# Reordered opening of the hybrid gated block: loads over two queues, row statistics partly on VectorE, earlier T4 difference, S4 weight split moved to the large-tile pool

A Trainium2 kernel in Tile, reviewed for correctness before it was run.

## The reference

~~~python
import jax, jax.numpy as jnp
from jax import lax
import numpy as np
D_MODEL = 1024
BATCH = 1
SEQ = 1024
DEPTH = 1
CHUNK = 64
WIDTH_A = D_MODEL
A_GROUPS = 8
A_GROUP_DIM = WIDTH_A // A_GROUPS
SPATIAL_CHUNK = 128
WIDTH_B = D_MODEL
B_GROUPS = 8
CONV_WIDTH = 3
SEG_WIDTHS = [WIDTH_A, WIDTH_A, WIDTH_A,
              WIDTH_B, WIDTH_B, WIDTH_B, WIDTH_B,
              D_MODEL, D_MODEL]
PROJ_WIDTH = int(sum(SEG_WIDTHS))
SPLIT_POINTS = [int(v) for v in np.cumsum(SEG_WIDTHS)[:-1]]
EPS = 1e-6
kernel_name = "hybrid_gmlp_shortconv_gated_block"
def rmsnorm(x, g):
    xf = x.astype(jnp.float32)
    r = lax.rsqrt(jnp.mean(xf * xf, axis=-1, keepdims=True) + EPS)
    return (xf * r).astype(x.dtype) * g
def spatial_gating(u, v, v_norm_g, w_spatial, b_spatial):
    bsz, seq, _ = v.shape
    n_chunks = seq // SPATIAL_CHUNK
    u = jax.nn.gelu(u, approximate=False)
    v = rmsnorm(jax.nn.gelu(v, approximate=False), v_norm_g)
    v = v.reshape(bsz, n_chunks, SPATIAL_CHUNK, A_GROUPS, A_GROUP_DIM)
    tril = jnp.tril(jnp.ones((SPATIAL_CHUNK, SPATIAL_CHUNK), dtype=bool))
    w_s = jnp.where(tril[None], w_spatial, jnp.zeros((), w_spatial.dtype))
    mixed = jnp.einsum('gts,bnsgc->bntgc', w_s, v) + b_spatial.T[None, None, :, :, None]
    return u * mixed.reshape(bsz, seq, WIDTH_A)
def short_gated_conv(x_b, c_b, b_b, conv_w):
    seq = x_b.shape[1]
    hc = c_b * x_b
    padded = jnp.pad(hc, ((0, 0), (CONV_WIDTH - 1, 0), (0, 0)))
    conv = padded[:, 0:seq, :] * conv_w[0]
    for k in range(1, CONV_WIDTH):
        conv = conv + padded[:, k:k + seq, :] * conv_w[k]
    return b_b * conv
def setup_inputs(seed: int = 0) -> dict:
    key = jax.random.key(seed)
    ks = jax.random.split(key, 11)
    x = jax.random.normal(ks[0], (BATCH, SEQ, D_MODEL), jnp.float32)
    norm_g = 1.0 + 0.02 * jax.random.normal(ks[1], (DEPTH, D_MODEL), jnp.float32)
    w_in = jax.random.normal(ks[2], (DEPTH, D_MODEL, PROJ_WIDTH), jnp.float32) * D_MODEL ** -0.5
    v_norm_g = 1.0 + 0.02 * jax.random.normal(ks[3], (DEPTH, WIDTH_A), jnp.float32)
    w_spatial = jax.random.normal(ks[4], (DEPTH, A_GROUPS, SPATIAL_CHUNK, SPATIAL_CHUNK), jnp.float32) * (0.5 * SPATIAL_CHUNK ** -0.5)
    b_spatial = 1.0 + 0.02 * jax.random.normal(ks[5], (DEPTH, A_GROUPS, SPATIAL_CHUNK), jnp.float32)
    conv_w = jax.random.normal(ks[6], (DEPTH, CONV_WIDTH, WIDTH_B), jnp.float32) * CONV_WIDTH ** -0.5
    w_branch_a = jax.random.normal(ks[7], (DEPTH, WIDTH_A, D_MODEL), jnp.float32) * WIDTH_A ** -0.5
    w_branch_b = jax.random.normal(ks[8], (DEPTH, WIDTH_B, D_MODEL), jnp.float32) * WIDTH_B ** -0.5
    w_out = jax.random.normal(ks[9], (DEPTH, D_MODEL, D_MODEL), jnp.float32) * D_MODEL ** -0.5
    final_norm_g = 1.0 + 0.02 * jax.random.normal(ks[10], (D_MODEL,), jnp.float32)
    return {"x": x, "norm_g": norm_g, "w_in": w_in, "v_norm_g": v_norm_g,
            "w_spatial": w_spatial, "b_spatial": b_spatial, "conv_w": conv_w,
            "w_branch_a": w_branch_a, "w_branch_b": w_branch_b, "w_out": w_out,
            "final_norm_g": final_norm_g}
def reference(x, norm_g, w_in, v_norm_g, w_spatial, b_spatial, conv_w,
              w_branch_a, w_branch_b, w_out, final_norm_g):
    for layer in range(DEPTH):
        h = rmsnorm(x, norm_g[layer])
        proj = jnp.einsum('bsd,de->bse', h, w_in[layer])
        u_a, v_a, z_a, x_b, c_b, b_b, z_b, g_a, g_b = jnp.split(proj, SPLIT_POINTS, axis=-1)
        y_a = spatial_gating(u_a, v_a, v_norm_g[layer], w_spatial[layer], b_spatial[layer]) * jax.nn.silu(z_a)
        y_b = short_gated_conv(x_b, c_b, b_b, conv_w[layer]) * jax.nn.silu(z_b)
        ya_d = jnp.einsum('bse,ed->bsd', y_a, w_branch_a[layer])
        yb_d = jnp.einsum('bse,ed->bsd', y_b, w_branch_b[layer])
        merged = jax.nn.sigmoid(g_a) * ya_d + jax.nn.sigmoid(g_b) * yb_d
        x = x + jnp.einsum('bsd,de->bse', merged, w_out[layer])
    return rmsnorm(x, final_norm_g)
_drawn_inputs = setup_inputs
def setup_inputs(seed=0):
    import zlib
    import numpy as np
    out = dict(_drawn_inputs(seed))
    spreads = {}
    factors = {'norm_g': 3.816, 'v_norm_g': 8.0, 'b_spatial': 8.0, 'final_norm_g': 2.922}
    for name, (base, spread) in spreads.items():
        noise = np.random.default_rng([zlib.crc32(name.encode()), seed]).standard_normal(out[name].shape)
        drawn = base * np.exp(spread * noise) if base else spread * noise
        out[name] = __import__('jax').numpy.asarray(drawn.astype(out[name].dtype))
    for name, factor in factors.items():
        out[name] = (out[name] * factor).astype(out[name].dtype)
    return out
~~~

## The kernel before

This version passed the check below.

~~~python
from contextlib import ExitStack
import concourse.bass as bass
import concourse.tile as tile
from concourse import mybir
from concourse.masks import make_identity
from concourse._compat import with_exitstack
F32 = mybir.dt.float32
F32R = mybir.dt.float32r
BF16 = mybir.dt.bfloat16
AF = mybir.ActivationFunctionType
ALU = mybir.AluOpType
P = 128
EPS = 1e-6
@with_exitstack
def hybrid_block(ctx: ExitStack, tc: tile.TileContext, x, x_t, columns, w_in, w_spatial_t,
                 b_spatial, w_branch_a, w_branch_b, w_out, final_norm_g, out):
    nc = tc.nc
    _, S, D = x.shape
    KT = D // P
    NT = S // P
    G = KT
    NH = 512
    HP = KT // 2
    ET = mybir.EngineType
    const = ctx.enter_context(tc.tile_pool(name="const", bufs=1))
    small = ctx.enter_context(tc.tile_pool(name="small", bufs=3))
    tp = ctx.enter_context(tc.tile_pool(name="tp", bufs=20))
    pp = ctx.enter_context(tc.tile_pool(name="pp", bufs=10))
    rp = ctx.enter_context(tc.tile_pool(name="rp", bufs=2))
    ps = ctx.enter_context(tc.tile_pool(name="ps", bufs=8, space=bass.MemoryType.PSUM))
    dp = ctx.enter_context(tc.tile_pool(name="dp", bufs=1, space=bass.MemoryType.DRAM))
    def big(name, dt=F32):
        return tp.tile([P, 2 * D], dt, tag="t", name=name)
    def page(name, dt=F32):
        return pp.tile([P, D], dt, tag="p", name=name)
    def rawt(name):
        return rp.tile([P, 2 * D], F32, tag="r", name=name)
    def psum(name):
        return ps.tile([P, NH], F32, tag="ps", name=name)
    def dram(name, shape):
        return dp.tile(shape, F32, name=name)
    halves = [slice(h * NH, (h + 1) * NH) for h in range(2)]
    ident = const.tile([P, P], F32, name="ident")
    make_identity(nc, ident)
    mhalf = const.tile([P, 1], F32, name="mhalf")
    nc.gpsimd.memset(mhalf, -0.5)
    def rsqrt_mean(sums, name, r=None):
        t = EPS
        for n, ss in enumerate(sums):
            u = small.tile([P, 1], F32, tag=f"rs{n}", name=f"{name}{n}")
            nc.gpsimd.tensor_scalar(u, ss, 1.0 / D, t, ALU.mult, ALU.add)
            t = u
        if r is None:
            r = small.tile([P, 1], F32, tag="rsr", name=name + "r")
        nc.gpsimd.tensor_tensor(r, t, mhalf, ALU.pow)
        return r
    def split(hi, lo, src):
        nc.scalar.copy(hi, src)
        nc.vector.tensor_tensor(lo, src, hi.bitcast(F32), ALU.subtract)
    PASSES = ((0, 0), (1, 0), (0, 1))
    def mm(acc, a, b, start, stop, check=True):
        for n, (i, j) in enumerate(PASSES):
            nc.tensor.matmul(acc, a[i], b[j], start=start and n == 0, stop=stop and n == 2,
                             skip_group_check=not check)
    def block4(t):
        return t.rearrange("p (k t) -> p k t", k=HP)
    wv = w_in[0]
    BLOCKS = ["B11", "B21", "B22", "T1", "T2", "T4", "T3"]
    T, raw_h = {}, {}
    def tiles(t):
        return t.rearrange("p k (i t) -> p k i t", t=P)
    def part(n, m, i0, i1, k0=0, k1=HP):
        if (n, m) not in T:
            T[n, m] = block4(big(f"{n}_{m}", F32R))
            T[n] = [T.get((n, q)) for q in range(2)]
        src, hi = raw_h[n][:, k0:k1, i0:i1], tiles(T[n, 0])[:, k0:k1, i0:i1]
        if m == 0:
            nc.scalar.copy(hi, src)
        else:
            tt(tiles(T[n, 1])[:, k0:k1, i0:i1], src, hi.bitcast(F32), ALU.subtract)
    def by_tiles(n, m=(0, 1)):
        for i in (0, 2):
            for q in m:
                part(n, q, i, i + 2)
    def by_channels(n, m=(0, 1)):
        for k in (0, 2):
            for q in m:
                part(n, q, 0, HP, k, k + 2)
    tt = nc.vector.tensor_tensor
    v_d = dram("v_d", [S, D])
    vss = const.tile([P, 2 * NT], F32, name="vss")
    rv = const.tile([P, NT], F32, name="rv")
    def v_out(i, h, pv):
        vt = page(f"v{h}_{i}")[:, :NH]
        nc.scalar.activation(vt, pv, AF.Gelu)
        sq = small.tile([P, NH], BF16, tag="junk", name=f"vsq{h}_{i}", bufs=1)
        nc.scalar.activation(sq, vt, AF.Square, accum_out=vss[:, 2 * i + h:2 * i + h + 1])
        nc.sync.dma_start(v_d[i * P:(i + 1) * P, halves[h]], vt)
    cols = const.tile([P, 5 * G], F32, name="cols")
    cwT, g_col = cols[:, :4 * G], cols[:, 4 * G:]
    rx = const.tile([P, NT], F32, name="rx")
    with tc.manual_schedule(engines={ET.SP, ET.PE, ET.Activation, ET.DVE, ET.Pool}):
        x2 = [big(f"x{n}") for n in range(HP)]
        xs = [x2[i // 2][:, (i % 2) * D:(i % 2 + 1) * D] for i in range(NT)]
        for n, th, kh in (("B11", 0, 0), ("B21", 0, 1), ("T1", 1, 0), ("B22", 1, 1)):
            raw_h[n] = big(f"{n}_raw").rearrange("p (i k t) -> p k i t", i=HP, k=HP)
        def load_x(i):
            nc.sync.dma_start(xs[i], x[0, i * P:(i + 1) * P, :])
        def load_t(n, i0, i1):
            th, kh = {"B11": (0, 0), "B21": (0, 1), "T1": (1, 0), "B22": (1, 1)}[n]
            nc.sync.dma_start(raw_h[n].rearrange("p k i t -> p i k t")[:, i0:i1], x_t[:, th, kh, i0:i1])
        w_raw = {"A11": block4(rawt("wv_A11")), "A12": block4(rawt("wv_A12"))}
        def v_rows(n, j):
            kh, h = {"A11": (0, 0), "A12": (1, 0), "A21": (0, 1), "A22": (1, 1)}[n]
            rows = wv[(kh * HP + 2 * j) * P:(kh * HP + 2 * j + 2) * P, D + h * NH:D + (h + 1) * NH]
            nc.sync.dma_start(w_raw[n][:, 2 * j:2 * j + 2, :], rows.rearrange("(j p) e -> p j e", p=P))
        for cs in halves:
            nc.sync.dma_start(xs[0][:, cs], x[0, :P, cs])
        nc.sync.dma_start(cols, columns)
        load_t("B11", 0, 1)
        v_rows("A11", 0)
        for cs in halves:
            nc.sync.dma_start(xs[1][:, cs], x[0, P:2 * P, cs])
        v_rows("A11", 1)
        load_t("B11", 1, 2)
        load_x(2)
        load_t("B11", 2, 3)
        load_x(3)
        load_t("B11", 3, 4)
        load_t("B21", 0, 2)
        load_t("B21", 2, 4)
        for j in range(2):
            v_rows("A12", j)
        load_x(4)
        load_x(5)
        load_t("T1", 0, 2)
        for n in ("A21", "A22"):
            w_raw[n] = block4(big(f"wv_{n}"))
        for j in range(2):
            for n in ("A21", "A22"):
                v_rows(n, j)
        load_t("B22", 0, 2)
        load_x(6)
        load_x(7)
        load_t("T1", 2, 4)
        load_t("B22", 2, 4)
        warm = psum("warm")
        for _ in range(18):
            nc.tensor.transpose(warm[:, :P], ident, ident)
        rbc = [psum(f"rbc{h}").rearrange("p (i t) -> p i t", t=P) for h in range(2)]
        def square_x(i, parts=(slice(0, D),)):
            ss = [small.tile([P, 1], F32, tag=f"ss{n}", name=f"ss{i}{n}") for n in range(len(parts))]
            for n, cs in enumerate(parts):
                sq = small.tile([P, D], BF16, tag="junk", name=f"sq{i}{n}", bufs=1)[:, cs]
                nc.scalar.activation(sq, xs[i][:, cs], AF.Square, accum_out=ss[n])
            rsqrt_mean(ss, f"rx{i}", rx[:, i:i + 1])
        def spread(i):
            nc.tensor.matmul(rbc[i // HP][:, i % HP], rx[:, i:i + 1].to_broadcast([P, P]), ident, start=True, stop=True)
        def norm(n, i0, i1):
            th, kh = {"B11": (0, 0), "B21": (0, 1), "T1": (1, 0), "B22": (1, 1)}[n]
            for k in range(HP):
                o = raw_h[n][:, k, i0:i1]
                g = g_col[:, kh * HP + k:kh * HP + k + 1]
                nc.vector.scalar_tensor_tensor(o, o, g, rbc[th][:, i0:i1], ALU.mult, ALU.mult)
        def v_mm(bank, w, t, m, start=True):
            for k in range(HP):
                mm(bank, [h[:, k, m * P:(m + 1) * P] for h in T[t]], w[k], start and k == 0, k == HP - 1, start)
        def v_exact(bank, w, t, m, k0=0, k1=HP):
            for k in range(k0, k1):
                nc.tensor.matmul(bank, raw_h[t][:, k, m], w[:, k], start=k == 0, stop=k == HP - 1)
        def v_hi(n, j):
            hi, lo = (page(f"wv{n}{j}_{m}", F32R).rearrange("p (j e) -> p j e", j=2) for m in ("hi", "lo"))
            nc.scalar.copy(hi, w_raw[n][:, 2 * j:2 * j + 2, :])
            return hi, lo
        def v_lo(n, j, hi, lo):
            tt(lo, w_raw[n][:, 2 * j:2 * j + 2, :], hi.bitcast(F32), ALU.subtract)
            return [(hi[:, k, :], lo[:, k, :]) for k in range(2)]
        def v_parts(n):
            return [w for j in range(2) for w in v_lo(n, j, *v_hi(n, j))]
        def v_sum(o, a, b, op=ALU.subtract):
            for js in (slice(0, 2), slice(2, 4)):
                tt(w_raw[o][:, js], w_raw[a][:, js], w_raw[b][:, js], op)
        vx, vz, ve, vq = [], [], [], {}
        def snap(q, m, bank):
            if q not in vq:
                vq[q] = block4(big("v" + q))
            nc.scalar.copy(vq[q][:, m, :], bank)
        def p1(m, k0=0, k1=HP):
            if k0 == 0:
                vx.append(psum(f"vx{m}"))
            v_exact(vx[m], w_raw["A11"], "B11", m, k0, k1)
        def p2(m):
            vz.append(psum(f"vz{m}"))
            v_mm(vz[m], w2, "B21", m)
        def p5(m):
            ve.append(psum(f"ve{m}"))
            v_exact(ve[m], w_raw["S1"], "T1", m)
        def diff(o, a, b, i0, i1):
            for i in range(i0, i1, 2):
                tt(raw_h[o][:, :, i:i + 2], raw_h[a][:, :, i:i + 2], raw_h[b][:, :, i:i + 2], ALU.subtract)
        square_x(0, halves)
        spread(0)
        norm("B11", 0, 1)
        square_x(1, halves)
        p1(0, 0, 2)
        spread(1)
        norm("B11", 1, 2)
        p1(0, 2)
        square_x(2)
        p1(1, 0, 2)
        spread(2)
        norm("B11", 2, 3)
        square_x(3)
        p1(1, 2)
        snap("C11", 0, vx[0])
        p1(2, 0, 1)
        spread(3)
        norm("B21", 0, 2)
        norm("B11", 3, 4)
        p1(2, 1)
        part("B21", 0, 0, 2)
        norm("B21", 2, 4)
        part("B21", 1, 0, 2)
        w2 = [v_hi("A12", 0)]
        part("B21", 0, 2, 4)
        p1(3)
        w2.append(v_hi("A12", 1))
        w2 = [w for j in range(2) for w in v_lo("A12", j, *w2[j])]
        part("B21", 1, 2, 4)
        for m in (1, 2):
            snap("C11", m, vx[m])
        square_x(4)
        square_x(5)
        vz.append(psum("vz0"))
        for n, (i, j) in enumerate(PASSES):
            for k in range(HP):
                nc.tensor.matmul(vz[0], T["B21"][i][:, k, :P], w2[k][j], start=n + k == 0, stop=(n, k) == (2, HP - 1))
        snap("C11", 3, vx[3])
        spread(4)
        spread(5)
        norm("T1", 0, 2)
        diff("T1", "T1", "B11", 0, 2)
        by_tiles("B11", [0])
        snap("P2", 0, vz[0])
        p2(1)
        w_raw["S1"], w_raw["S3"], w_raw["S4"] = w_raw["A22"], w_raw["A21"], w_raw["A12"]
        w_raw["S2"] = block4(big("wv_S2"))
        v_sum("S1", "A21", "A22", ALU.add)
        square_x(6)
        square_x(7)
        p2(2)
        snap("P2", 1, vz[1])
        v_sum("S2", "S1", "A11")
        norm("B22", 0, 2)
        raw_h["T2"] = big("T2_raw").rearrange("p (i k t) -> p k i t", i=HP, k=HP)
        diff("T2", "B22", "T1", 0, 2)
        p2(3)
        p5(0)
        spread(6)
        spread(7)
        snap("P2", 2, vz[2])
        part("T1", 0, 0, 2)
        part("T2", 0, 0, 2)
        norm("T1", 2, 4)
        diff("T1", "T1", "B11", 2, 4)
        snap("P2", 3, vz[3])
        ws2 = [v_hi("S2", j) for j in range(2)]
        p5(1)
        norm("B22", 2, 4)
        diff("T2", "B22", "T1", 2, 4)
        part("T2", 0, 2, 4)
        part("T2", 1, 0, 2)
        part("T1", 0, 2, 4)
        p5(2)
        ws2 = [w for j in range(2) for w in v_lo("S2", j, *ws2[j])]
        part("T2", 1, 2, 4)
        p5(3)
        v_sum("S3", "A11", "A21")
        ws3 = [v_hi("S3", j) for j in range(2)]
        raw_h["T3"] = big("T3_raw").rearrange("p (i k t) -> p k i t", i=HP, k=HP)
        diff("T3", "T2", "B11", 0, 4)
        by_tiles("T3")
        ws3 = [w for j in range(2) for w in v_lo("S3", j, *ws3[j])]
        for h in range(2):
            ms = slice(2 * h, 2 * h + 2)
            tt(vq["C11"][:, ms], vq["P2"][:, ms], vq["C11"][:, ms], ALU.add)
        v_sum("S4", "A12", "S2")
    def tt_halves(out_, a, b, op):
        for js in (slice(0, 2), slice(2, 4)):
            tt(out_[:, js, :], a[:, js, :], b[:, js, :], op)
    for m in range(HP):
        v_out(m, 0, vq["C11"][:, m, :])
    def h_parts(n):
        by_channels(n)
    def weights(w, c0, name, early=False):
        raw = rawt(name + "_raw").rearrange("p (b k e) -> p b k e", b=2, k=KT)
        for b in range(2):
            nc.sync.dma_start(raw[:, b], w[:, c0 + b * NH:c0 + b * NH + P].rearrange("(k p) e -> p k e", p=P))
        def parts(n, src):
            if early:
                t = big(f"{name}_{n}", F32R).rearrange("p (m k e) -> p m k e", m=2, k=KT)
                hi, lo = t[:, 0], t[:, 1]
            else:
                hi, lo = (page(f"{name}_{n}{m}", F32R).rearrange("p (k e) -> p k e", k=KT) for m in ("hi", "lo"))
            split(hi, lo, src)
            return [[t[:, kh * HP:(kh + 1) * HP, :] for t in (hi, lo)] for kh in range(2)]
        w_ = {}
        w_["A11"], w_["A12"] = parts("a", raw[:, 0])
        a22 = page(name + "_a22", F32R).rearrange("p (b k e) -> p b k e", b=2, k=HP)
        split(a22[:, 0], a22[:, 1], raw[:, 1, HP:])
        w_["A22"] = [a22[:, 0], a22[:, 1]]
        tt = nc.vector.tensor_tensor
        s2, s4, s3, s1 = raw[:, 0, :HP], raw[:, 0, HP:], raw[:, 1, :HP], raw[:, 1, HP:]
        tt(s1, s3, s1, ALU.add)
        tt(s3, s2, s3, ALU.subtract)
        tt(s2, s1, s2, ALU.subtract)
        tt(s4, s4, s2, ALU.subtract)
        w_["S3"], w_["S1"] = parts("sh", raw[:, 1])
        w_["S2"], w_["S4"] = parts("sg", raw[:, 0])
        return w_
    def v_prep(p):
        sub = ALU.subtract
        if p == "P6":
            return ws2
        if p == "P7":
            return ws3
        if p == "P3":
            h_parts("B22")
            return v_parts("S4")
        for j in range(2):
            v_rows("A22", j)
        raw_h["T4"] = raw_h["B21"]
        diff("T4", "B21", "T2", 0, 4)
        h_parts("T4")
        return v_parts("A22")
    def v_norms(i):
        rsqrt_mean([vss[:, 2 * i + h:2 * i + h + 1] for h in range(2)], f"rv{i}", rv[:, i:i + 1])
    seq = [("P5", "T1"), ("P6", "T2"), ("P7", "T3"), ("P3", "B22"), ("P4", "T4")]
    wp = None
    for n, (p, t) in enumerate(seq):
        wn = v_prep(seq[n + 1][0]) if n + 1 < len(seq) else None
        q = {"P5": "C22", "P6": "C12", "P7": "C22", "P3": "C12"}.get(p)
        if q and q not in vq:
            vq[q] = block4(big("v" + q))
        if p == "P4":
            first_w = weights(wv, 4 * D, "pbc0", True)
            by_channels("B11", [1])
            by_channels("T1", [1])
        for m in range(HP):
            bank = (ve if p in ("P5", "P3") else vx)[m]
            if p != "P5":
                v_mm(bank, wp, t, m, False)
            if p in ("P5", "P6"):
                nc.scalar.copy(vq[q][:, m, :], bank)
            elif p == "P4":
                v_out(m, 1, bank)
                v_norms(m)
            else:
                o = vq[q][:, m, :]
                tt(o, bank, o, ALU.add)
                v_out(m + HP, int(p == "P7"), o)
                if p == "P3":
                    v_norms(m + HP)
        wp = wn
    def product(bank, a, b, start, check=True):
        for k in range(HP):
            mm(bank, [t[:, k, :] for t in a], [t[:, k, :] for t in b], start and k == 0, k == HP - 1, check)
    def step(w, c0, T, name, w_=None):
        w_ = w_ or weights(w, c0, name)
        C = big(name).rearrange("p (b t) -> p b t", b=2)
        lo, hi = halves
        px, pe, pz = psum(name + "_x"), psum(name + "_e"), psum(name + "_z")
        add = lambda o, a: nc.vector.tensor_tensor(o, a, o, ALU.add)
        product(px, w_["A11"], T["B11"], True)
        nc.scalar.copy(C[:, 0, lo], px)
        product(pe, w_["S1"], T["T1"], True)
        nc.scalar.copy(C[:, 1, hi], pe)
        product(px, w_["S2"], T["T2"], False, False)
        nc.scalar.copy(C[:, 0, hi], px)
        product(pz, w_["A12"], T["B21"], True)
        add(C[:, 0, lo], pz)
        product(px, w_["S3"], T["T3"], False, False)
        add(C[:, 1, hi], px)
        product(pe, w_["S4"], T["B22"], False, False)
        add(C[:, 0, hi], pe)
        product(px, w_["A22"], T["T4"], False, False)
        return C, px
    def activate(C, px, fn):
        nc.scalar.activation(C[:, 1, halves[0]], px, fn)
        nc.scalar.activation(C[:, 1, halves[1]], C[:, 1, halves[1]], fn)
        nc.scalar.activation(C[:, 0], C[:, 0], fn)
    def times(o, C, px, b):
        tt = nc.vector.tensor_tensor
        tt(o[:, 1, halves[0]], px, b[:, 1, halves[0]], ALU.mult)
        tt(o[:, 1, halves[1]], C[:, 1, halves[1]], b[:, 1, halves[1]], ALU.mult)
        tt(o[:, 0], C[:, 0], b[:, 0], ALU.mult)
    SEG = {"u": 0, "v": 1, "z": 2, "bx": 3, "bc": 4, "bb": 5, "bz": 6, "ga": 7, "gb": 8}
    def proj(seg, g, w_=None):
        return step(wv, SEG[seg] * D + g * P, T, f"p{seg}{g}", w_)
    y_d = {n: dram(f"y{n}_d", [P, HP, 7, NH]) for n in "ab"}
    def keep_y(n, g, y, t):
        t = t.rearrange("p b (h t) -> p (b h) t", h=2)
        lo, hi = halves
        tt = nc.vector.tensor_tensor
        tt(t[:, 0], y[:, 0, hi], y[:, 0, lo], ALU.subtract)
        tt(t[:, 1], y[:, 1, hi], t[:, 0], ALU.subtract)
        tt(t[:, 2], y[:, 1, lo], t[:, 1], ALU.subtract)
        tt(t[:, 3], y[:, 1, hi], y[:, 0, hi], ALU.subtract)
        nc.sync.dma_start(y_d[n][:, g, 0, :], y[:, 0, lo])
        nc.sync.dma_start(y_d[n][:, g, 1:3, :], y[:, 1].rearrange("p (h t) -> p h t", h=2))
        nc.sync.dma_start(y_d[n][:, g, 3:7, :], t)
    def y_blocks(n):
        T = {}
        for b in ("B11", "T1", "T2", "B21", "T3", "B22", "T4"):
            raw = block4(big(f"y{n}{b}"))
            for js in (slice(0, 2), slice(2, 4)):
                nc.sync.dma_start(raw[:, js, :], y_d[n][:, js, BLOCKS.index(b), :])
            T[b] = t_block(f"y{n}{b}", raw)
        return T
    for g in range(HP):
        c, px = proj("bc", g, None if g else first_w)
        nc.scalar.copy(c[:, 1, halves[0]], px)
        xx, px = proj("bx", g)
        times(c, xx, px, c)
        for b in range(2):
            col = lambda k: cwT[:, k * G + g + b * HP:k * G + g + b * HP + 1]
            nc.scalar.mul(xx[:, b], c[:, b], col(2))
            for t in (1, 2):
                nc.vector.scalar_tensor_tensor(xx[:, b, t:], c[:, b, :S - t], col(2 - t), xx[:, b, t:],
                                               ALU.mult, ALU.add)
        bb, px = proj("bb", g)
        times(xx, bb, px, xx)
        z, px = proj("bz", g)
        activate(z, px, AF.Silu)
        nc.vector.tensor_tensor(xx, xx, z, ALU.mult)
        keep_y("b", g, xx, z)
    cst = big("cst")
    wsT, b_bc = cst[:, :D], cst[:, D:]
    nc.sync.dma_start(wsT, w_spatial_t)
    nc.gpsimd.affine_select(wsT.rearrange("s (g t) -> s g t", g=G), wsT.rearrange("s (g t) -> s g t", g=G),
                            pattern=[[0, G], [1, P]], compare_op=ALU.is_ge, fill=0.0,
                            base=0, channel_multiplier=-1)
    nc.sync.dma_start(b_bc, b_spatial[0:1].rearrange("o g t -> o (g t)").to_broadcast([P, G * P]))
    for g in range(HP):
        u, px = proj("u", g)
        activate(u, px, AF.Gelu)
        v = big(f"va{g}").rearrange("p (b n c) -> p b n c", b=2, n=NT)
        for b in range(2):
            c0 = g * P + b * NH
            nc.sync.dma_start(v[:, b], v_d[:, c0:c0 + P].rearrange("(n p) c -> p n c", p=P))
            nc.vector.tensor_tensor(v[:, b], v[:, b], rv.unsqueeze(2).to_broadcast([P, NT, P]), ALU.mult)
        z, px = proj("z", g)
        activate(z, px, AF.Silu)
        nc.vector.tensor_tensor(u, u, z, ALU.mult)
        for b in range(2):
            gg_ = g + b * HP
            gvc = cwT[:, 3 * G + gg_:3 * G + gg_ + 1]
            bg = b_bc[:, gg_ * P:(gg_ + 1) * P].unsqueeze(1).to_broadcast([P, HP, P])
            for h in range(2):
                pm = psum(f"pm{g}{b}{h}")
                for n in range(HP):
                    nc.tensor.matmul(pm[:, n * P:(n + 1) * P], v[:, b, h * HP + n], wsT[:, gg_ * P:(gg_ + 1) * P],
                                     start=True, stop=True)
                nc.vector.scalar_tensor_tensor(z[:, b, halves[h]].rearrange("p (n t) -> p n t", t=P),
                                               pm.rearrange("p (n t) -> p n t", t=P), gvc, bg, ALU.mult, ALU.add)
        nc.vector.tensor_tensor(u, u, z, ALU.mult)
        keep_y("a", g, u, z)
    PAIRS = {"P1": ("A11", "B11"), "P2": ("A12", "B21"), "P3": ("S4", "B22"), "P4": ("A22", "T4"),
             "P5": ("S1", "T1"), "P6": ("S2", "T2"), "P7": ("S3", "T3")}
    CHAIN = {"P1": "x", "P6": "x", "P7": "x", "P4": "x", "P5": "e", "P3": "e", "P2": "z"}
    QS = {"C11": (0, 0), "C12": (0, 1), "C21": (1, 0), "C22": (1, 1)}
    PLAN = ([(n, p) for n in "ab" for p in ("P1", "P2", "P6", "P5", "P7", "P3", "P4")]
            + [("o", p) for p in ("P1", "P5", "P6", "P7", "P3", "P4", "P2")])
    W3 = {"a": w_branch_a[0], "b": w_branch_b[0], "o": w_out[0]}
    SUMS = ["S2", "S4", "S3", "S1"]
    s_d = {n: dram(f"s{n}_d", [P, 4, HP, NH]) for n in W3}
    g_d = {n: dram(f"g{n}_d", [P, HP, 2, S]) for n in "ab"}
    def weight_sums(n, j):
        rows = W3[n].rearrange("(b k p) e -> b p k e", b=2, p=P)
        t = []
        for b in range(2):
            t.append(big(f"s{n}{j}{b}").rearrange("p (h k e) -> p h k e", h=2, k=2))
            for k in range(2):
                nc.sync.dma_start(t[b][:, :, k], rows[b, :, 2 * j + k].rearrange("p (h e) -> p h e", h=2))
        a11, a21, a12, a22 = t[0][:, 0], t[0][:, 1], t[1][:, 0], t[1][:, 1]
        tt(a22, a21, a22, ALU.add)
        tt(a21, a11, a21, ALU.subtract)
        tt(a11, a22, a11, ALU.subtract)
        tt(a12, a12, a11, ALU.subtract)
        for q, src in enumerate((a11, a12, a21, a22)):
            nc.sync.dma_start(s_d[n][:, q, 2 * j:2 * j + 2], src)
    def quarter(src, name, place=big):
        t = block4(place(name))
        nc.sync.dma_start(t, src)
        return t
    raws, parts = {}, {}
    def load(i):
        n, p = PLAN[i]
        wn, tn = PAIRS[p]
        if wn in SUMS:
            src = s_d[n][:, SUMS.index(wn)]
        else:
            kh, ch = {"A11": (0, 0), "A12": (1, 0), "A21": (0, 1), "A22": (1, 1)}[wn]
            src = W3[n][kh * NH:(kh + 1) * NH, halves[ch]].rearrange("(k p) e -> p k e", p=P)
        raws[i] = [quarter(src, f"w{n}{p}", rawt)]
        if n != "o":
            raws[i].append(quarter(y_d[n][:, :, BLOCKS.index(tn), :], f"y{n}{p}"))
    def load_gate(i):
        n, p = PLAN[i]
        q = {"P2": "C11", "P7": "C22", "P3": "C12", "P4": "C21"}.get(p)
        if n != "o" and q:
            b, h = QS[q]
            sg[n, q] = quarter(g_d[n][:, :, b, halves[h]], f"sg{n}{q}")
    def by_k(t):
        return [tuple(m[:, k, :] for m in t) for k in range(HP)]
    def build(i):
        n, p = PLAN[i]
        wn, tn = PAIRS[p]
        w, t = raws[i][0], m_block(tn) if n == "o" else raws[i][1]
        th, tl = (block4(big(f"y{n}{p}_{m}", F32R)) for m in ("hi", "lo"))
        wk = []
        for j in range(2):
            js = slice(2 * j, 2 * j + 2)
            hi, lo = (page(f"w{n}{p}{m}{j}", F32R).rearrange("p (k e) -> p k e", k=2) for m in ("hi", "lo"))
            split(hi, lo, w[:, js, :])
            wk += [(hi[:, k, :], lo[:, k, :]) for k in range(2)]
            split(th[:, js, :], tl[:, js, :], t[:, js, :])
        parts[i] = wk, by_k((th, tl))
    def tiles_of_product(banks, stat, mov, start):
        for g in range(HP):
            gs = slice(g * P, (g + 1) * P)
            for k in range(HP):
                mm(banks[g], [t[:, gs] for t in stat[k]], mov[k], start and k == 0, k == HP - 1, start)
            yield g
    bank, Q, sg = {}, {}, {}
    def chain(n, p):
        c = n + CHAIN[p]
        start = c not in bank
        if start:
            bank[c] = [psum(f"{c}{g}") for g in range(HP)]
        return bank[c], start
    def branch_product(i):
        n, p = PLAN[i]
        stat, mov = parts[i]
        banks, start = chain(n, p)
        q = {"P1": "C11", "P6": "C12", "P5": "C22", "P2": "C11", "P7": "C22", "P3": "C12", "P4": "C21"}[p]
        if (n, q) not in Q:
            Q[n, q] = block4(big(f"{n}{q}"))
        o = Q[n, q]
        for g in tiles_of_product(banks, stat, mov, start):
            acc = banks[g]
            if p in ("P1", "P6", "P5"):
                nc.scalar.copy(o[:, g, :], acc)
                continue
            gs = slice(g, g + 1) if p == "P4" and n == "b" else slice(g - 1, g + 1)
            if p == "P4":
                tt(o[:, g, :], acc, sg[n, q][:, g, :], ALU.mult)
            else:
                tt(o[:, g, :], acc, o[:, g, :], ALU.add)
                if g % 2:
                    tt(o[:, gs, :], o[:, gs, :], sg[n, q][:, gs, :], ALU.mult)
            if n == "b" and (g % 2 or p == "P4"):
                tt(o[:, gs, :], o[:, gs, :], Q["a", q][:, gs, :], ALU.add)
    O, XF, SS, mt = [], {}, {}, []
    def load_rows():
        fg_bc = big("fg_bc")[:, :D]
        nc.sync.dma_start(fg_bc, final_norm_g.rearrange("(o d) -> o d", o=1).to_broadcast([P, D]))
        for m in range(HP):
            o = big(f"o{m}").rearrange("p (b e) -> p b e", b=2)
            for b in range(2):
                i = m + b * HP
                nc.sync.dma_start(o[:, b], x[0, i * P:(i + 1) * P, :])
            O.append(o)
        return fg_bc
    def m_block(b):
        C11, C12, C21, C22 = (Q.get(("b", q)) for q in QS)
        sub = ALU.subtract
        if b == "T1":
            mt.append(block4(big("mt")))
            tt_halves(mt[0], C12, C11, sub)
        elif b == "T2":
            tt_halves(mt[0], C22, mt[0], sub)
        elif b == "T3":
            tt_halves(C12, C22, C12, sub)
        elif b == "T4":
            tt_halves(mt[0], C21, mt[0], sub)
        return {"B11": C11, "B22": C22, "B21": C21, "T3": C12}.get(b) if b[0] == "B" or b == "T3" else mt[0]
    def square(src, n, name):
        sq = small.tile([P, D], BF16, tag="junk", name=f"osq{name}", bufs=1)[:, :n]
        ss = small.tile([P, 1], F32, tag="fss" + name[-1], name=f"oss{name}", bufs=4)
        nc.scalar.activation(sq, src, AF.Square, accum_out=ss)
        return ss
    def last_rows(m, stat, mov):
        o, xf, ss, c0 = O[m][:, 0], XF[m], [SS[m]], 0
        for h, c1 in enumerate([NH // 2, NH] if m == HP - 1 else [NH]):
            cs = slice(c0, c1)
            po = psum(f"po{m}{h}")[:, :c1 - c0]
            for k in range(HP):
                mm(po, [t[:, m * P:(m + 1) * P] for t in stat[k]], [t[:, cs] for t in mov[k]], k == 0, k == HP - 1)
            tt(o[:, cs], po, o[:, cs], ALU.add)
            ss.append(square(o[:, cs], c1 - c0, f"{m}{h}"))
            tt(xf[:, cs], o[:, cs], fg_bc[:, cs], ALU.mult)
            c0 = c1
        r = rsqrt_mean(ss, f"ro{m}")
        rows = out[0, m * P:(m + 1) * P]
        nc.scalar.mul(o[:, NH:], xf[:, NH:], r)
        nc.scalar.dma_start(rows[:, NH:], o[:, NH:])
        nc.vector.tensor_scalar(o[:, :NH], xf[:, :NH], r, None, ALU.mult)
        nc.sync.dma_start(rows[:, :NH], o[:, :NH])
    def out_product(i):
        p = PLAN[i][1]
        mov, stat = parts[i]
        if p == "P2":
            for m in range(HP):
                last_rows(m, stat, mov)
            return
        banks, start = chain("o", p)
        lo, hi = halves
        b, cs = {"P1": (0, lo), "P5": (1, hi), "P6": (1, lo), "P7": (1, hi), "P3": (1, lo), "P4": (0, hi)}[p]
        for m in tiles_of_product(banks, stat, mov, start):
            o = O[m][:, b]
            tt(o[:, cs], banks[m], o[:, cs], ALU.add)
            if p == "P3":
                r = rsqrt_mean([square(o, D, f"{m + HP}a")], f"ro{m + HP}")
                nc.vector.scalar_tensor_tensor(o, o, r, fg_bc, ALU.mult, ALU.mult)
                nc.sync.dma_start(out[0, (m + HP) * P:(m + HP + 1) * P], o)
            elif p == "P4":
                SS[m] = square(o[:, hi], NH, f"{m}s")
                if m % 2 == 0:
                    XF[m], XF[m + 1] = (lambda t: (t[:, :D], t[:, D:]))(big(f"xf{m}"))
                tt(XF[m][:, hi], o[:, hi], fg_bc[:, hi], ALU.mult)
    jobs = [(n, j) for n in W3 for j in range(2)]
    for i in range(2 * HP):
        n, g = "ab"[i // HP], i % HP
        C, px = proj("g" + n, g)
        activate(C, px, AF.Sigmoid)
        nc.sync.dma_start(g_d[n][:, g], C)
        if i < len(jobs):
            weight_sums(*jobs[i])
    load(0)
    build(0)
    load(1)
    load_gate(1)
    for i in range(len(PLAN)):
        if i + 2 < len(PLAN):
            load(i + 2)
            load_gate(i + 2)
        if PLAN[i] == ("b", "P7"):
            fg_bc = load_rows()
        if i + 1 < len(PLAN):
            build(i + 1)
        (out_product if PLAN[i][0] == "o" else branch_product)(i)
_INS = ["x", "x_t", "columns", "w_in", "w_spatial_t",
        "b_spatial", "w_branch_a", "w_branch_b", "w_out", "final_norm_g"]
_OUTS = [((1, 1024, 1024), "float32")]
def kernel(**inputs):
    import numpy as _np
    import concourse.bacc as _bacc
    import concourse.tile as _tile
    from concourse import mybir as _mybir
    from concourse.bass_utils import run_bass_kernel_spmd as _run
    nc = _bacc.Bacc("TRN2", target_bir_lowering=False, num_devices=1, dynamic_dma_scratch_size=1024)
    arrays, args = {}, []
    x = _np.asarray(inputs["x"])
    h = x.shape[1] // 8
    lay = dict(inputs)
    lay["x_t"] = x[0].reshape(2, 4, h, 2, 4, 128).transpose(5, 0, 3, 1, 4, 2)
    lay["columns"] = _np.concatenate([_np.asarray(inputs[n]).reshape(-1, 128) for n in ("conv_w", "v_norm_g", "norm_g")]).T
    lay["w_spatial_t"] = _np.asarray(inputs["w_spatial"])[0].transpose(2, 0, 1).reshape(128, -1)
    for name in _INS:
        a = _np.ascontiguousarray(lay[name])
        arrays[f"in_{name}_dram"] = a
        args.append(nc.dram_tensor(f"in_{name}_dram", a.shape, _mybir.dt.from_np(a.dtype), kind="ExternalInput").ap())
    for i, (shape, dtype) in enumerate(_OUTS):
        dt = _mybir.dt.from_np(_np.dtype(dtype))
        args.append(nc.dram_tensor(f"out_{i}_dram", shape, dt, kind="ExternalOutput").ap())
    with _tile.TileContext(nc) as tc:
        hybrid_block(tc, *args)
    r = _run(nc, [arrays], core_ids=[0])
    got = tuple(r.results[0][f"out_{i}_dram"] for i in range(len(_OUTS)))
    return got[0]
~~~

## The change

The change shortens the opening of the kernel, where TensorE waits for the first rows of x and their norms. The first loads are shared between the SP and Activation queues, and the sums of squares of row tiles 0 and 1 move to VectorE through `tensor_tensor_reduce`, which folds in 1/D and EPS. More warm-up transposes run, and the ScalarE, VectorE and TensorE work is interleaved more tightly by splitting p1 and p2 over k. The T4 difference is computed inside the hand-ordered block, and the S4 weight halves take large tiles so that they need not wait for pages.

~~~diff
--- before.py
+++ after.py
@@ -105,38 +105,39 @@
         for n, th, kh in (("B11", 0, 0), ("B21", 0, 1), ("T1", 1, 0), ("B22", 1, 1)):
             raw_h[n] = big(f"{n}_raw").rearrange("p (i k t) -> p k i t", i=HP, k=HP)
         def load_x(i):
             nc.sync.dma_start(xs[i], x[0, i * P:(i + 1) * P, :])
-        def load_t(n, i0, i1):
-            th, kh = {"B11": (0, 0), "B21": (0, 1), "T1": (1, 0), "B22": (1, 1)}[n]
-            nc.sync.dma_start(raw_h[n].rearrange("p k i t -> p i k t")[:, i0:i1], x_t[:, th, kh, i0:i1])
+        HALVES = {"B11": (0, 0), "B21": (0, 1), "T1": (1, 0), "B22": (1, 1)}
+        def load_t(n, i0, i1, eng=nc.sync):
+            th, kh = HALVES[n]
+            eng.dma_start(raw_h[n].rearrange("p k i t -> p i k t")[:, i0:i1], x_t[:, th, kh, i0:i1])
         w_raw = {"A11": block4(rawt("wv_A11")), "A12": block4(rawt("wv_A12"))}
         def v_rows(n, j):
             kh, h = {"A11": (0, 0), "A12": (1, 0), "A21": (0, 1), "A22": (1, 1)}[n]
             rows = wv[(kh * HP + 2 * j) * P:(kh * HP + 2 * j + 2) * P, D + h * NH:D + (h + 1) * NH]
             nc.sync.dma_start(w_raw[n][:, 2 * j:2 * j + 2, :], rows.rearrange("(j p) e -> p j e", p=P))
-        for cs in halves:
-            nc.sync.dma_start(xs[0][:, cs], x[0, :P, cs])
-        nc.sync.dma_start(cols, columns)
-        load_t("B11", 0, 1)
+        def load_half(i, h, eng=nc.sync):
+            eng.dma_start(xs[i][:, halves[h]], x[0, i * P:(i + 1) * P, halves[h]])
+        for n in ("A21", "A22"):
+            w_raw[n] = block4(big(f"wv_{n}"))
+        load_half(0, 0)
+        load_half(0, 1, nc.scalar)
+        load_t("B11", 0, 1, nc.scalar)
+        nc.scalar.dma_start(cols, columns)
         v_rows("A11", 0)
-        for cs in halves:
-            nc.sync.dma_start(xs[1][:, cs], x[0, P:2 * P, cs])
+        for h in range(2):
+            load_half(1, h)
         v_rows("A11", 1)
         load_t("B11", 1, 2)
-        load_x(2)
-        load_t("B11", 2, 3)
-        load_x(3)
-        load_t("B11", 3, 4)
-        load_t("B21", 0, 2)
-        load_t("B21", 2, 4)
+        for i in (2, 3):
+            load_x(i)
+            load_t("B11", i, i + 1)
         for j in range(2):
+            load_t("B21", 2 * j, 2 * j + 2)
             v_rows("A12", j)
         load_x(4)
         load_x(5)
         load_t("T1", 0, 2)
-        for n in ("A21", "A22"):
-            w_raw[n] = block4(big(f"wv_{n}"))
         for j in range(2):
             for n in ("A21", "A22"):
                 v_rows(n, j)
         load_t("B22", 0, 2)
@@ -144,33 +145,46 @@
         load_x(7)
         load_t("T1", 2, 4)
         load_t("B22", 2, 4)
         warm = psum("warm")
-        for _ in range(18):
-            nc.tensor.transpose(warm[:, :P], ident, ident)
+        def keep_warm(n):
+            for _ in range(n):
+                nc.tensor.transpose(warm[:, :P], ident, ident)
+        keep_warm(24)
         rbc = [psum(f"rbc{h}").rearrange("p (i t) -> p i t", t=P) for h in range(2)]
-        def square_x(i, parts=(slice(0, D),)):
-            ss = [small.tile([P, 1], F32, tag=f"ss{n}", name=f"ss{i}{n}") for n in range(len(parts))]
-            for n, cs in enumerate(parts):
-                sq = small.tile([P, D], BF16, tag="junk", name=f"sq{i}{n}", bufs=1)[:, cs]
-                nc.scalar.activation(sq, xs[i][:, cs], AF.Square, accum_out=ss[n])
-            rsqrt_mean(ss, f"rx{i}", rx[:, i:i + 1])
+        def square_x(i):
+            ss = small.tile([P, 1], F32, tag="ss", name=f"ss{i}")
+            sq = small.tile([P, D], BF16, tag="junk", name=f"sq{i}", bufs=1)
+            nc.scalar.activation(sq, xs[i], AF.Square, accum_out=ss)
+            rsqrt_mean([ss], f"rx{i}", rx[:, i:i + 1])
+        def square_halves(i):
+            t = EPS
+            for h, cs in enumerate(halves):
+                sq = small.tile([P, NH], BF16, tag="junk_v", name=f"sq{i}{h}", bufs=1)
+                ss = small.tile([P, 1], F32, tag=f"ms{h}", name=f"ms{i}{h}")
+                nc.vector.tensor_tensor_reduce(sq, xs[i][:, cs], xs[i][:, cs], 1.0 / D, t, ALU.mult, ALU.add, ss)
+                t = ss
+            nc.gpsimd.tensor_tensor(rx[:, i:i + 1], t, mhalf, ALU.pow)
         def spread(i):
             nc.tensor.matmul(rbc[i // HP][:, i % HP], rx[:, i:i + 1].to_broadcast([P, P]), ident, start=True, stop=True)
         def norm(n, i0, i1):
-            th, kh = {"B11": (0, 0), "B21": (0, 1), "T1": (1, 0), "B22": (1, 1)}[n]
+            th, kh = HALVES[n]
             for k in range(HP):
                 o = raw_h[n][:, k, i0:i1]
                 g = g_col[:, kh * HP + k:kh * HP + k + 1]
                 nc.vector.scalar_tensor_tensor(o, o, g, rbc[th][:, i0:i1], ALU.mult, ALU.mult)
-        def v_mm(bank, w, t, m, start=True):
-            for k in range(HP):
+        def v_mm(bank, w, t, m, start=True, k0=0, k1=HP):
+            for k in range(k0, k1):
                 mm(bank, [h[:, k, m * P:(m + 1) * P] for h in T[t]], w[k], start and k == 0, k == HP - 1, start)
         def v_exact(bank, w, t, m, k0=0, k1=HP):
             for k in range(k0, k1):
                 nc.tensor.matmul(bank, raw_h[t][:, k, m], w[:, k], start=k == 0, stop=k == HP - 1)
         def v_hi(n, j):
-            hi, lo = (page(f"wv{n}{j}_{m}", F32R).rearrange("p (j e) -> p j e", j=2) for m in ("hi", "lo"))
+            if n == "S4":
+                t = big(f"wv{n}{j}", F32R).rearrange("p (m j e) -> p m j e", m=2, j=2)
+                hi, lo = t[:, 0], t[:, 1]
+            else:
+                hi, lo = (page(f"wv{n}{j}_{m}", F32R).rearrange("p (j e) -> p j e", j=2) for m in ("hi", "lo"))
             nc.scalar.copy(hi, w_raw[n][:, 2 * j:2 * j + 2, :])
             return hi, lo
         def v_lo(n, j, hi, lo):
             tt(lo, w_raw[n][:, 2 * j:2 * j + 2, :], hi.bitcast(F32), ALU.subtract)
@@ -188,83 +202,88 @@
         def p1(m, k0=0, k1=HP):
             if k0 == 0:
                 vx.append(psum(f"vx{m}"))
             v_exact(vx[m], w_raw["A11"], "B11", m, k0, k1)
-        def p2(m):
-            vz.append(psum(f"vz{m}"))
-            v_mm(vz[m], w2, "B21", m)
-        def p5(m):
-            ve.append(psum(f"ve{m}"))
-            v_exact(ve[m], w_raw["S1"], "T1", m)
+        def p2(m, k0=0, k1=HP):
+            if k0 == 0:
+                vz.append(psum(f"vz{m}"))
+            v_mm(vz[m], w2, "B21", m, True, k0, k1)
+        def p5(m, k0=0, k1=HP):
+            if k0 == 0:
+                ve.append(psum(f"ve{m}"))
+            v_exact(ve[m], w_raw["S1"], "T1", m, k0, k1)
         def diff(o, a, b, i0, i1):
             for i in range(i0, i1, 2):
                 tt(raw_h[o][:, :, i:i + 2], raw_h[a][:, :, i:i + 2], raw_h[b][:, :, i:i + 2], ALU.subtract)
-        square_x(0, halves)
+        square_halves(0)
         spread(0)
+        keep_warm(8)
         norm("B11", 0, 1)
-        square_x(1, halves)
-        p1(0, 0, 2)
+        square_halves(1)
+        p1(0, 0, 3)
         spread(1)
         norm("B11", 1, 2)
-        p1(0, 2)
+        p1(0, 3)
         square_x(2)
-        p1(1, 0, 2)
+        p1(1, 0, 3)
         spread(2)
         norm("B11", 2, 3)
         square_x(3)
-        p1(1, 2)
         snap("C11", 0, vx[0])
+        p1(1, 3)
         p1(2, 0, 1)
         spread(3)
+        norm("B11", 3, 4)
+        w2 = [v_hi("A12", 0)]
+        p1(2, 1)
         norm("B21", 0, 2)
-        norm("B11", 3, 4)
-        p1(2, 1)
+        snap("C11", 1, vx[1])
         part("B21", 0, 0, 2)
+        w2[0] = v_lo("A12", 0, *w2[0])
+        w2.append(v_hi("A12", 1))
         norm("B21", 2, 4)
+        square_x(4)
         part("B21", 1, 0, 2)
-        w2 = [v_hi("A12", 0)]
+        w2 = w2[0] + v_lo("A12", 1, *w2[1])
+        p1(3)
+        square_x(5)
         part("B21", 0, 2, 4)
-        p1(3)
-        w2.append(v_hi("A12", 1))
-        w2 = [w for j in range(2) for w in v_lo("A12", j, *w2[j])]
         part("B21", 1, 2, 4)
-        for m in (1, 2):
+        for m in (2, 3):
             snap("C11", m, vx[m])
-        square_x(4)
-        square_x(5)
         vz.append(psum("vz0"))
         for n, (i, j) in enumerate(PASSES):
             for k in range(HP):
                 nc.tensor.matmul(vz[0], T["B21"][i][:, k, :P], w2[k][j], start=n + k == 0, stop=(n, k) == (2, HP - 1))
-        snap("C11", 3, vx[3])
+        p2(1, 0, 1)
         spread(4)
         spread(5)
         norm("T1", 0, 2)
         diff("T1", "T1", "B11", 0, 2)
         by_tiles("B11", [0])
         snap("P2", 0, vz[0])
-        p2(1)
+        p2(1, 1)
         w_raw["S1"], w_raw["S3"], w_raw["S4"] = w_raw["A22"], w_raw["A21"], w_raw["A12"]
         w_raw["S2"] = block4(big("wv_S2"))
         v_sum("S1", "A21", "A22", ALU.add)
-        square_x(6)
-        square_x(7)
+        snap("P2", 1, vz[1])
         p2(2)
-        snap("P2", 1, vz[1])
         v_sum("S2", "S1", "A11")
         norm("B22", 0, 2)
         raw_h["T2"] = big("T2_raw").rearrange("p (i k t) -> p k i t", i=HP, k=HP)
         diff("T2", "B22", "T1", 0, 2)
+        snap("P2", 2, vz[2])
         p2(3)
+        square_x(6)
+        snap("P2", 3, vz[3])
+        square_x(7)
         p5(0)
         spread(6)
         spread(7)
-        snap("P2", 2, vz[2])
         part("T1", 0, 0, 2)
         part("T2", 0, 0, 2)
         norm("T1", 2, 4)
         diff("T1", "T1", "B11", 2, 4)
-        snap("P2", 3, vz[3])
         ws2 = [v_hi("S2", j) for j in range(2)]
         p5(1)
         norm("B22", 2, 4)
         diff("T2", "B22", "T1", 2, 4)
@@ -284,8 +303,10 @@
         for h in range(2):
             ms = slice(2 * h, 2 * h + 2)
             tt(vq["C11"][:, ms], vq["P2"][:, ms], vq["C11"][:, ms], ALU.add)
         v_sum("S4", "A12", "S2")
+        raw_h["T4"] = raw_h["B21"]
+        diff("T4", "B21", "T2", 0, 4)
     def tt_halves(out_, a, b, op):
         for js in (slice(0, 2), slice(2, 4)):
             tt(out_[:, js, :], a[:, js, :], b[:, js, :], op)
     for m in range(HP):
@@ -328,10 +349,8 @@
             h_parts("B22")
             return v_parts("S4")
         for j in range(2):
             v_rows("A22", j)
-        raw_h["T4"] = raw_h["B21"]
-        diff("T4", "B21", "T2", 0, 4)
         h_parts("T4")
         return v_parts("A22")
     def v_norms(i):
         rsqrt_mean([vss[:, 2 * i + h:2 * i + h + 1] for h in range(2)], f"rv{i}", rv[:, i:i + 1])
~~~

## The check

The check is the build for the chip, then a run in the instruction-level simulator with its race detector on. The run must end, and the outputs must be finite and agree with the reference within bounds. The ways it can end:

A. it passes
B. a data race: two accesses to the same memory (SBUF, PSUM or DRAM) that nothing orders, a PSUM bank conflict among them
C. a semaphore race: a wait that different increments can meet, or an increment or clear that is not ordered with a wait and can change what the wait sees
D. deadlock or hang: instructions wait on each other for ever, whether the build finds the cycle, the simulator stops, or the run times out
E. NaN or inf turns up in an output or on the way
F. wrong values: finite, but they differ from the reference by more than the check allows
G. a read of memory that was never written or still holds another tile's data, or an access out of bounds
H. the build refuses the kernel: no space, an operand or instruction that the hardware rules do not allow, or a check of the builder such as low-precision accumulation
I. the chip stops the program with an error

## The review, before the run

**New VectorE statistic (least trusted).** The call is `tensor_tensor_reduce(sq, xs[i][:, cs], xs[i][:, cs], 1.0 / D, t, ALU.mult, ALU.add, ss)`. No other line of the kernel uses this instruction. With product, scale, initial value and reduce op read in that order, the first call gives EPS + Σx²/D over half the row. The second call starts from `ms0` and completes the mean. The Pool `pow` with `mhalf` then gives the same rx as `rsqrt_mean`.

Two things are not shown by code: that the initial value may be a [P, 1] tile, and that a BF16 main output beside an F32 accumulator is accepted. The ScalarE squares already use that dtype pair. Even if the sum used BF16-rounded products, rx would move by only about 3e-5. Both calls run on VectorE in order, and `junk_v` has one slot that is never read.

**SBUF space.** The large pools take 20×8 + 10×4 + 2×8 = 216 KiB per partition. Counting 32-byte padding, const and small were about 3.8 KiB and become about 4.9 KiB: `junk_v` adds 1 KiB, and ms0, ms1 and ss replace ss0 and ss1. The total is about 221 KiB. The Trainium skill's SBUF page gives 224 KiB active, and the kernel asks for only 1 KiB of DMA scratch, so it fits.

**Tag "t", 20 slots.** Inside the block 23 tiles are first written. The four x tiles are dead by `square_x(7)`, before `part("T1", 0, 0, 2)`, so the peak is about 19.

After the block, at `wvS41`, the live tiles are:
- five raws: B11, T4 (in B21's tile), T1, A22, B22;
- vC11, C22 and C12;
- eight finished parts;
- B22's two parts and S4's two tiles.

That is exactly 20. T2_raw is already gone because `diff("T4", "B21", "T2", 0, 4)` moved up. T4's two parts follow when B22_raw and vC11 are released, and neither release depends on T4. The `pbc0` weights and B11_1 wait at most for P3, which needs none of them. There is no cycle.

**Pages, 10 slots.** w2 takes 4, ws2 takes 4, and ws3's 4 need two of w2's pages, free after `p2(3)`. S4 no longer competes, so pressure falls.

**PSUM, 8 banks.** `warm` now lives until `keep_warm(8)`, when only `rbc0` is also live. At `spread(4)` the banks are vx0–3, vz0, vz1 and rbc1, with rbc0 as a possible eighth. At `p5(0)` they are vx0–3, rbc1, vz2, vz3 and ve0, which is 8, with vz0 and vz1 already released by earlier `snap` calls on ScalarE. Each later ve bank needs a snap that precedes it.

**Split accumulation.** `p2(1, 0, 1)` starts vz1 at k=0, and `p2(1, 1)` continues with start false and stops at k=3. The spreads between them write rbc1, another bank. The PSUM page's rule that a starting matmul clears flags over its own bank therefore does no harm. The `p1(0, 0, 3)` / `p1(0, 3)` split has the same shape as before.

**Engine order.** `spread(1)` needs `square_halves(1)`, which follows `norm("B11", 0, 1)` on VectorE, which needs only `spread(0)`. `snap("C11", 3, …)` follows `p1(3)`, and no TensorE work ahead of it waits on that snap. `snap("P2", 3, …)` precedes `square_x(7)`, and `p2(3)` does not need row 7. No loop closes.

**T4 in place.** All four `part("B21", …)` calls have read raw B21 before the overwrite. T2's value is final by then.

**Loads.** The Activation queue writes the second half of x0, B11 tile 0 and `cols`. These are disjoint from SP's slices, and Tile orders the readers.

**Shapes and lists.** The S4 view is 2×2×512 = 2048 elements, with the same (hi, lo) pairs as the page form. `w2[0] + v_lo("A12", 1, *w2[1])` has four entries, in k order. `HALVES` holds the same pairs as the literals it replaces.

Chances: A 83%, B 2%, C 1%, D 3%, E 1%, F 2%, G 1%, H 6%, I 1%.

Forecast: A

## The result

The version passed the check. It also gave the right result on a Trainium2 chip.

## Why

**The two-step mean.** The first `tensor_tensor_reduce` starts from EPS and the second from its result, through `t = ss`. The pass and the correct chip result show that the [P, 1] starting value and the BF16 main output are accepted.

Sharing an engine is not enough to order the pair. The Trainium skill's VectorE performance page reports that a [P, 1] statistic used by the very next VectorE operation is read stale when no semaphore stands between them. Here `ss` is a Tile tile, written by one call and read by the next, so Tile records the dependency and adds any wait needed.

Had the second call also started from EPS, `ms1` would hold only half of the row's sum. rx would then be about 1.4 times too large for the first two row tiles (not run). Losing EPS would move a mean near one by only about 1e-6, so the result says little about EPS.

**T4 in place.** `raw_h["T4"] = raw_h["B21"]` makes the difference overwrite raw B21. Its readers are the four `part("B21", …)` calls, all earlier in code order, and p2 reads the split parts instead. T2 is final after `diff("T2", "B22", "T1", 2, 4)`. A `part("B21", 1, …)` call placed below the T4 difference would have subtracted the old high part from a changed raw tile (not run).

**Split accumulation.** `p2(1, 0, 1)` opens vz1 at k=0, and `p2(1, 1)` goes on from k=1. The test `start and k == 0` gives only one start, and `stop` comes at k = HP-1. The spreads in between write rbc1, another bank. On the chip, a start test on `k == k0` would have discarded the first k's products (not run).

**PSUM slots.** Eight banks serve the opening, and the allocations follow TensorE's code order:
- vz2 can take rbc0's bank after `norm("B21", 2, 4)`.
- vz3, ve0, ve1 and ve2 follow the snaps of vz0, vz1, vz2 and vz3.
- ve3 needs rbc1's bank, because vx0–3 and ve0–3 make eight. The last reader of rbc1 is `norm("B22", 2, 4)`, which stands before `p5(2)` and does not need p5(3).

**Large tiles.** With S4 in tag "t", the count at `wvS41` is 20 of 20: five raw tiles, three v quarters, eight finished parts, and two tiles each for B22's parts and S4. vC11 is among them, and its last readers are the earlier `v_out(m, 0, …)` calls. The next tiles wait on holders that come earlier in code order. The early T4 difference also releases T2_raw before this point. With the old position the count would be 21, but vC11's release could cover it, so the move is not shown to be necessary (not run).

**Weights.** `w2[0]` changes from a pair to a list of two pairs, and `w2[0] + v_lo("A12", 1, *w2[1])` restores four pairs in k order.

**Loads.** SP and the Activation queue write different halves of x tile 0, so they need no order between them. Tile orders the later readers.

The evidence does not settle which rounding the reduce applies before it accumulates, how close the output lies to the bounds, or whether the opening became faster.

## On a chip

This version also gave the right result on a Trainium2 chip, so that gap is closed for the run made. A simulator pass alone would have left open how the chip's VectorE chains a reduce through a [P, 1] value written by the previous instruction; the skill's VectorE performance page measures stale reads of a `tensor_reduce` statistic used as the next operation's scalar operand when no wait separates the two.

## The review in hindsight

The forecast of A was right. The deciding steps were the slot counts and the T4 ordering: exactly 20 large tiles at `wvS41`, eight banks at `p5(0)`, and all four `part("B21", …)` calls before the overwrite.

Two arguments were weaker than their conclusions. "Both calls run on VectorE in order" was given as what orders the chained reduce. Program order on VectorE does not by itself make such a read safe; the dependency that Tile tracks through `ss` does.

"Each later ve bank needs a snap that precedes it" fails for ve3. Four vx and four ve banks fill PSUM, so ve3 waits for rbc1, whose last reader is `norm("B22", 2, 4)` on VectorE. That line also precedes `p5(3)`, so the conclusion survives.

The doubt about the starting value and the output dtype was rightly stated as something no code showed. Only the run closed it.

## What to carry to other kernels

When a reduction is split into chained calls, check that the second starts from the first's result and that a tracked dependency, not engine order alone, joins them. When work is moved earlier onto a buffer it overwrites, list every reader of the old contents and place each in code order. When a hand-ordered section is rearranged, name for each new tile or bank the one it replaces and that one's last access, read or write, whichever engine it is on.
